# A change to a kernel

A Trainium2 kernel in Tile. Each change is traced through the code before it is run; then its result is given, and at the end why.

## The inputs

From the reference program:

~~~python
D_MODEL = 1024
BATCH = 1
SEQ = 256
DEPTH = 2
DEC_BATCH = 8
DEC_SEQ = 4
PAST_LEN = 256
PAGE_SIZE = 128
N_BRANCH = 4
POOL_GROUPS = 4
POOL_GROUP_W = 64
POOL_W = POOL_GROUPS * POOL_GROUP_W
POOL_WINDOWS = (2, 4, 8, 16)
POOL_STATE = 15
CONF_W = 256
CONF_K = 31
SCONV_W = 256
SCONV_K = 3
N_HEADS = 8
HEAD_DIM = 64
ATT_W = N_HEADS * HEAD_DIM
IDX_HEADS = 4
IDX_DIM = 64
TOPK_MAX = 256
Q_BLOCK = 128
ROPE_THETA = 10000.0
PE_DIM = 256
D_FF = ((8 * D_MODEL + 3 * 256 - 1) // (3 * 256)) * 256
ALPHA = (2 * DEPTH) ** 0.25
BETA = (8 * DEPTH) ** -0.25
LN_EPS = 1e-5
IN_SPLITS = (N_BRANCH * D_MODEL, POOL_W, 2 * CONF_W, 3 * SCONV_W, ATT_W, ATT_W, ATT_W,
             IDX_HEADS * IDX_DIM, IDX_DIM, IDX_HEADS)
IN_COLS = sum(IN_SPLITS)
kernel_name = 'hybrid_pool_conformer_shortconv_dsa_step'
~~~

The reference program's inputs, by name, type and shape:

~~~text
x_prompt: float32 [1, 256, 1024]
x_sample: float32 [8, 4, 1024]
cache_k: float32 [2, 20, 128, 8, 64]
cache_v: float32 [2, 20, 128, 8, 64]
cache_kidx: float32 [2, 20, 128, 64]
state_pool: float32 [2, 8, 15, 256]
state_conv: float32 [2, 8, 30, 256]
state_sconv: float32 [2, 8, 2, 256]
page_table: int32 [8, 2]
p_prompt: float32 [2, 1, 256, 256]
p_sample: float32 [2, 8, 4, 256]
w_in: float32 [2, 1024, 7492]
pool_mix: float32 [2, 4, 64, 64]
pool_scale: float32 [2, 256]
conv_w: float32 [2, 31, 256]
conv_b: float32 [2, 256]
conv_ln_g: float32 [2, 256]
conv_ln_b: float32 [2, 256]
sconv_w: float32 [2, 3, 256]
w_br_pool: float32 [2, 256, 1024]
w_br_conv: float32 [2, 256, 1024]
w_br_sconv: float32 [2, 256, 1024]
w_br_attn: float32 [2, 512, 1024]
w_o: float32 [2, 1024, 1024]
ln1_g: float32 [2, 1024]
ln1_b: float32 [2, 1024]
w_ffn_in: float32 [2, 1024, 5632]
w_ffn_out: float32 [2, 2816, 1024]
w_pe: float32 [2, 256, 1024]
w_pg: float32 [2, 1024, 1024]
ln2_g: float32 [2, 1024]
ln2_b: float32 [2, 1024]
~~~

## The kernel

This version passes the check below. Parts that the changes do not touch are left out, as marked.

~~~python
import math
from contextlib import ExitStack
import numpy as np
import concourse.bass as bass
import concourse.tile as tile
from concourse import mybir
from concourse.bass import ds
F32 = mybir.dt.float32
F32R = mybir.dt.float32r
I32 = mybir.dt.int32
AF = mybir.ActivationFunctionType
OP = mybir.AluOpType
AX = mybir.AxisListType
L = 2
D = 1024
KD = 8
TP = 256
NB = 8
TS = 4
NS = NB * TS
N = TP + NS
H = 8
DH = 64
FF = 2816
KF = FF // 128
PHYS = 20
PG = 128
ALPHA = (2 * L) ** 0.25
EPS = 1e-5
TOP_P = 64
TOP_S = 65
NEG = -3.0e38
MARK = -3.3e38
BIG = -1.0e30
G = 8
C_GATE, C_POOL, C_CONF, C_SC, C_Q, C_K, C_V, C_QI, C_KI = 0, 4096, 4352, 4864, 5632, 6144, 6656, 7168, 7424
CE = 30 + TP + NB * 34
PE_ = 15 + TP + NB * 19
SE = 2 + TP + NB * 6
NTILES = L * (27 * 8 + 32 * 8 + 80 + 64 + 44 * 8 + 176 + 16 + 64)
NGROUPS = NTILES // G
def constants():
    c = {}
    half = 32
    inv = np.float32(10000.0) ** (-np.arange(half, dtype=np.float32) / np.float32(half))
    pos = np.concatenate([np.arange(TP), np.tile(TP + np.arange(TS), NB)]).astype(np.float32)
    ang = (pos[:, None] * inv[None, :]).astype(np.float32)
    cos, sin = np.cos(ang).T, np.sin(ang).T
    c["cos"] = np.tile(cos, (4, 1))
    c["sin"] = np.tile(np.concatenate([-sin, sin]), (2, 1))
    c["ident"] = np.eye(128)
    c["o1024"] = np.full((128, 128), 1.0 / 1024)
    q = np.arange(128)
    tri = q[None, :] > q[:, None]
    c["cbad"] = np.concatenate([np.zeros((128, 128)), tri * 1.0], 1)
    bt = np.arange(NS)
    b_, t_ = bt // TS, bt % TS
    ok = (b_[:, None] == b_[None, :]) & (t_[None, :] <= t_[:, None])
    vb = np.zeros((128, NS))
    vb[:NS] = np.where(ok, 0.0, NEG)
# ... lines 61 to 63 left out
    hs = np.zeros((128, 128))
    hs[:4] = np.arange(4)[:, None] == rh[None, :]
    c["hsel"] = hs
    c["delta"] = ((rb * TS + rt)[:, None] == bt[None, :]) * 1.0
    j, h, t = r // 32, r // 4 % 8, r % 4
    sh = np.zeros((128, 2, 128))
    for f in range(2):
        sh[:NS, f] = bt[:, None] == ((4 * f + j) * TS + t)[None, :]
    c["selh"] = sh.reshape(128, 256)
    c["hmask"] = (h[:, None] == (np.arange(H))[None, :]) * 1.0
    c["sel16"] = ((j * TS + t)[:, None] == np.arange(16)[None, :]) * 1.0
    win = np.array([2, 4, 8, 16])
    w = win[np.stack([r // 64, 2 + r // 64], 1)]
    c["iwin"] = 1.0 / w
    c["icnt"] = (1.0 / np.minimum(w[:, :, None], np.arange(1, 17)[None, None, :])).reshape(128, 32)
    c["eps"] = np.full((128, 1), EPS)
    off, parts = {}, ([], [])
    for k, a in c.items():
        i = 0 if k in ("cos", "sin", "o1024", "eps", "iwin", "icnt") else 1
        off[k] = (i, sum(p.shape[1] for p in parts[i]), a.shape[1])
        parts[i].append(a)
    return [np.concatenate(p, 1).astype(np.float32) for p in parts], off
CONST, COFF = constants()
PAR = {"pool_scale": (0, 2), "conv_b": (2, 2), "cg": (4, 2), "cb": (6, 2), "g1": (8, 8), "b1": (16, 8),
       "g2": (24, 8), "b2": (32, 8), "conv_w": (40, 62), "sconv_w": (102, 6), "mix": (108, 256)}
NPAR = 364
LAG = 3
NWARM = 3
class Task:
    def __init__(self, gen, low):
        self.gen, self.wake, self.done, self.low = gen, 0, False, low
class Builder:
    AHEAD_DMA, AHEAD_HI, AHEAD_LO = 5, 3, 2
    NAX, NB_, NS_ = 4, 14, 9
    def __init__(self, tc, ctx, d):
        self.tc, self.nc, self.d = tc, tc.nc, d
        p = lambda name, **k: ctx.enter_context(tc.tile_pool(name=name, **k))
        self.cst = p("cst", bufs=1)
        self.wp = p("wp", bufs=1)
        self.sb = p("sb", bufs=1)
# ... lines 104 to 112 left out
        self.ax_freed = []
        self.hold = False
    def mm(self):
        return self.ps.tile([128, 512], F32, name="mm", tag="mm", bufs=4)
    def ax(self):
        return self.ps.tile([128, 512], F32, name="ax", tag="ax", bufs=self.NAX)
    def s(self, dt=F32, n=N):
        return self.sb.tile([128, n], dt, name="s", tag="s", bufs=self.NS_)
    def b(self, shape, dt=F32):
        self.b_live += 1
        assert self.b_live <= self.NB_, "no slot"
        return self.sb.tile(shape, dt, name="b", tag="b", bufs=self.NB_)
    def free(self, n=1):
        self.b_live -= n
    def get_b(self, shape, dt=F32):
        while self.b_live >= self.NB_:
            yield 1
        return self.b(shape, dt)
    def drop_ax(self, tick):
        self.ax_live -= sum(n for t, n in self.ax_freed if t <= tick)
        self.ax_freed = [f for f in self.ax_freed if f[0] > tick]
    def get_ax(self, n=1):
        self.drop_ax(self.tick)
        while self.ax_live + n > self.NAX:
            yield 1
            self.drop_ax(self.tick)
        self.ax_live += n
        t = [self.ax() for _ in range(n)]
        return t[0] if n == 1 else t
    def free_ax(self, n=1):
        self.ax_freed.append((self.tick + 1, n))
    def c(self, k):
        i, o, n = COFF[k]
        return self.cts[i][:, o:o + n]
    def par(self, k):
        o, n = PAR[k]
        return self.prm[:, o:o + n]
    def start(self, gen, low=False):
        t = Task(gen, low)
        self.tasks.append(t)
        return t
    def step(self, t):
        try:
            r = next(t.gen)
        except StopIteration:
            t.done = True
            self.tasks.remove(t)
            return
        if isinstance(r, int):
            t.wake = self.tick + r
        else:
            self.left[0] -= r[0]
            self.left[1] -= r[1]
    def side(self):
        self.tick += 1
        for i in range(2):
            self.left[i] = min(self.left[i], 0.0) + self.budget[i]
        while min(self.left) > 0:
            ready = [t for t in self.tasks if t.wake <= self.tick]
            if not ready:
                break
            ready = [t for t in ready if not t.low] or ready
            for t in ready:
                if not t.done and min(self.left) > 0:
                    self.step(t)
    def cost(self, d, a):
        self.left[0] -= d
        self.left[1] -= a
    def finish(self, t):
        n = 0
        while not t.done:
            if t.wake <= self.tick:
                self.step(t)
            else:
                self.tick += 1
                for u in list(self.tasks):
                    if u is not t and u.wake <= self.tick:
                        self.step(u)
            n += 1
            assert n < 3000, "stuck"
    def fetch(self, g, only=0):
        nc = self.nc
        to = [min(g + a, NGROUPS - 1) if only in (0, i + 1) else -1
              for i, a in enumerate((self.AHEAD_DMA, self.AHEAD_HI, self.AHEAD_LO))]
        while self.ndma <= to[0]:
            t = self.wp.tile([128, G * 128], F32, name="wraw", tag="wraw", bufs=4)
            for c in cut(self.ndma):
                nc.sync.dma_start(t[:, c], self.d["w"][self.ndma][:, c])
            self.raw[self.ndma] = t
            self.ndma += 1
        while self.nhi <= to[1]:
            t = self.wp.tile([128, G * 128], F32R, name="whi", tag="whi", bufs=4)
            for c in cut(self.nhi):
                nc.scalar.activation(t[:, c], self.raw[self.nhi][:, c], AF.Copy)
            self.hi[self.nhi] = t
            self.nhi += 1
        while self.nlo <= to[2]:
            t = self.wp.tile([128, G * 128], F32R, name="wlo", tag="wlo", bufs=3)
            raw = self.raw.pop(self.nlo)
            for c in cut(self.nlo):
                nc.vector.tensor_tensor(t[:, c], raw[:, c], self.hi[self.nlo][:, c].bitcast(F32), op=OP.subtract)
            self.lo[self.nlo] = t
            self.nlo += 1
    def W(self, key):
        n = len(self.keys)
        self.keys.append(key)
        g, i = divmod(n, G)
        if i == 0:
            self.hi.pop(g - 1, None)
            self.lo.pop(g - 1, None)
            self.group = g
            self.fetch(g, 1 if self.hold else 0)
            self.side()
        return self.hi[g][:, i * 128:(i + 1) * 128], self.lo[g][:, i * 128:(i + 1) * 128]
    def mm3(self, out, key, rh, rl, first, last):
        wh, wl = self.W(key)
        m = self.nc.tensor.matmul
        m(out, wh, rh, start=first, stop=False)
        m(out, wh, rl, start=False, stop=False)
        m(out, wl, rh, start=False, stop=last)
    def proj(self, name, cols, rh, rl, nk, row0=0, bank=None):
        outs = [(bank or self.mm)() for _ in cols]
        for k in range(nk):
            for o, c in zip(outs, cols):
                self.mm3(o[:, :N], (name, self.l, row0 + k * 128, c), rh[:, k], rl[:, k], k == 0, k == nk - 1)
        return [o[:, :N] for o in outs]
    def outer(self, name, cols, rh, rl, nk):
        outs = []
        def part(k):
            if not outs:
                outs.extend((self.mm if i < 4 else self.ax)()[:, :N] for i in range(len(cols)))
            n, m = 0, self.nc.tensor.matmul
            while n < len(cols):
                now = min(G - len(self.keys) % G, len(cols) - n) if k < nk - 1 else 1
                w = [(outs[i], *self.W((name, self.l, k * 128, cols[i]))) for i in range(n, n + now)]
                for o, wh, wl in w:
                    m(o, wh, rh[:, k], start=k == 0, stop=False)
                for o, wh, wl in w:
                    m(o, wl, rh[:, k], start=False, stop=False)
                for o, wh, wl in w:
                    m(o, wh, rl[:, k], start=False, stop=k == nk - 1)
                n += now
        return outs, part
    def split(self, h, l, src):
        self.nc.scalar.activation(h, src, AF.Copy)
        self.nc.vector.tensor_tensor(l, src, h.bitcast(F32), op=OP.subtract)
    def ln_part(self, k):
        nc, xf = self.nc, self.xf
        if k == 0:
            self.lnt = self.b([128, 4, N])
        elif k == 1:
            nc.gpsimd.tensor_tensor(self.lnt[:, 0], xf[:, 0], xf[:, 1], op=OP.add)
        elif k < 4:
            nc.gpsimd.tensor_tensor(self.lnt[:, 0], self.lnt[:, 0], xf[:, k], op=OP.add)
        else:
            self.sqs.append(k)
    def ln_flush(self, n):
        for k in self.sqs[:n]:
            self.ln_square(k)
        del self.sqs[:n]
    def ln_pivot(self, scale=None):
        nc, xf = self.nc, self.xf
        p = self.ax()[:, :N]
        nc.tensor.matmul(p, self.c("o1024"), self.lnt[:, 0], start=True, stop=True)
        nc.scalar.activation(p, p, AF.Copy, scale=2.0)
        for k in (4, 5, 6, 7):
            if scale:
                nc.vector.scalar_tensor_tensor(xf[:, k], xf[:, k], scale, p, op0=OP.mult, op1=OP.subtract)
            else:
                nc.vector.tensor_tensor(xf[:, k], xf[:, k], p, op=OP.subtract)
        for k in range(4):
            nc.vector.tensor_tensor(xf[:, k], xf[:, k], p, op=OP.subtract)
        self.sqs = [0, 1, 2, 3]
    def ln_square(self, k):
        nc, xf, (sd, sq) = self.nc, self.xf, (self.lnt[:, 1], self.lnt[:, 2])
        if k == 0:
            nc.scalar.activation(sq, xf[:, k], AF.Square)
        elif k < KD - 1:
            t = self.s()
            nc.scalar.activation(t, xf[:, k], AF.Square)
            nc.gpsimd.tensor_tensor(sq, sq, t, op=OP.add)
        else:
            nc.scalar.activation(self.lnt[:, 0], xf[:, k], AF.Square)
        if k == 5:
            nc.vector.tensor_tensor(sd, xf[:, 4], xf[:, 5], op=OP.add)
        elif k == 6:
            nc.vector.tensor_tensor(sd, sd, xf[:, 6], op=OP.add)
    def ln_warm(self, f=AF.Sqrt):
        t = self.sb.tile([128, 1], F32, name="warm", tag="warm", bufs=1)
        self.nc.scalar.activation(t, self.c("eps"), f)
    def ln(self, g, b, after=None, fill={}):
        nc, xf = self.nc, self.xf
        g, b = self.par(g), self.par(b)
        q = N // 4
        st, mu = self.ax(), self.ax()[:, :N]
        m4, s4 = st[:, :q], st[:, q:2 * q]
        o = self.c("o1024")
        def quarters(out, src, first=False, last=False):
            for j in range(4):
                nc.tensor.matmul(out[32 * j:32 * j + 32], o[:, :32], src[:, q * j:q * j + q], start=first, stop=last)
        d, d2, d7, d72 = self.lnt[:, 1], self.lnt[:, 2], xf[:, KD - 1], self.lnt[:, 0]
        self.fetch(self.group, 3)
        out = {}
        if 0 in fill:
            out[0] = fill[0]()
        nc.tensor.matmul(mu, o, d, start=True, stop=False)
        quarters(m4, d, first=True)
        quarters(m4, d7)
        quarters(s4, d2)
        quarters(s4, d72, last=True)
        nc.tensor.matmul(mu, o, d7, start=False, stop=True)
        if 1 in fill:
            out[1] = fill[1]()
        t = [self.sb.tile([128, q], F32, name="q", tag="q", bufs=3) for _ in range(3)]
        nc.scalar.activation(t[0], m4, AF.Square)
        nc.vector.tensor_tensor(t[1], s4, t[0], op=OP.subtract)
        if 0 in fill:
            out[0]()
        nc.scalar.activation(t[2], t[1], AF.Sqrt, bias=self.c("eps"))
        mus = self.lnt[:, 3]
        nc.scalar.activation(mus, mu, AF.Copy)
        self.fetch(self.group - 1, 2)
        nc.vector.reciprocal(t[1], t[2])
        if 1 in fill:
            out[1]()
        rs = self.ax()[:, :N]
        for j in range(4):
            nc.tensor.matmul(rs[:, q * j:q * j + q], self.c("ident")[:, 32 * j:32 * j + 1].to_broadcast([128, 128]),
                             t[1], start=True, stop=True)
        if 2 in fill:
            out[2] = fill[2]()
        nd = 2 if after else 3
        for k in range(nd):
            nc.vector.tensor_tensor(xf[:, k], xf[:, k], mu, op=OP.subtract)
        for k in range(nd, KD):
            nc.gpsimd.tensor_tensor(xf[:, k], xf[:, k], mus, op=OP.subtract)
        ys = {}
        def first(k):
            y = ys[k] = self.s()
            nc.vector.tensor_tensor(y, xf[:, k], rs, op=OP.mult)
            if after:
                nc.scalar.activation(self.xh[:, k], y, AF.Identity, bias=b[:, k:k + 1], scale=g[:, k:k + 1])
        def second(k):
            y = ys.pop(k)
            if not after and k not in (3, 7):
                nc.scalar.activation(xf[:, k], y, AF.Identity, bias=b[:, k:k + 1], scale=g[:, k:k + 1])
            else:
                nc.vector.tensor_scalar(xf[:, k], y, g[:, k:k + 1], b[:, k:k + 1], op0=OP.mult, op1=OP.add)
            if after:
                nc.vector.tensor_tensor(self.xl[:, k], xf[:, k], self.xh[:, k].bitcast(F32), op=OP.subtract)
            elif k in (0, 1, 3, 5, 6, 7):
                c = slice(k - 1 if k in (3, 5) else k, k + 1)
                nc.sync.dma_start(self.d["y"][:, c], xf[:, c])
        first(0)
        if 2 in fill:
            out[2]()
        second(0)
        first(1)
        for k in range(2, KD + 2):
            if k < KD:
                first(k)
            if k <= KD:
                second(k - 1)
            if k == 2:
                self.hold = False
                self.fetch(self.group)
            if after:
# ... lines 380 to 383 left out
    def rope(self, out, ps, rows):
        nc = self.nc
        sw = self.s()
        for a in range(0, rows, 64):
            nc.scalar.activation(sw[a:a + 32], ps[a + 32:a + 64], AF.Copy)
            nc.scalar.activation(sw[a + 32:a + 64], ps[a:a + 32], AF.Copy)
        nc.vector.tensor_tensor(out, ps[:rows], self.c("cos")[:rows], op=OP.mult)
        nc.gpsimd.tensor_tensor(sw[:rows], sw[:rows], self.c("sin")[:rows], op=OP.mult)
        nc.gpsimd.tensor_tensor(out, out, sw[:rows], op=OP.add)
        self.cost(1.0, 1.3)
    def qkv(self, qs):
        nc, l = self.nc, self.l
        x = (self.xh, self.xl, KD)
        qi = self.sb.tile([128, 2, N], F32, name="qi", tag="qi", bufs=1)
        ki = self.sb.tile([128, N], F32, name="ki", tag="ki", bufs=1)
        wi = self.sb.tile([4, N], F32, name="wi", tag="wi", bufs=1)
# ... lines 400 to 404 left out
        self.rope(ki[:64], a, 64)
        nc.scalar.activation(wi, a[64:68], AF.Copy)
        nc.gpsimd.dma_start(self.d["kio"][l], ki[:64])
        self.idx = [self.start(self.index_prompt()), self.start(self.index_sample())]
        for c in range(4):
            self.rope(q[:, c], self.proj("w_in", [C_Q + 128 * c], *x)[0], 128)
        for c in range(4):
            self.rope(k[:, c], self.proj("w_in", [C_K + 128 * c], *x)[0], 128)
        nc.gpsimd.dma_start(self.d["ko"][l], k)
        for c in range(4):
            nc.scalar.activation(v[:, c], self.proj("w_in", [C_V + 128 * c], *x)[0], AF.Copy)
            self.cost(0, 0.3)
        nc.gpsimd.dma_start(self.d["vo"][l], v)
    def seg(self, e, c, st, w):
        return (e[:, c, st:st + TP],
                e[:, c, st + TP:st + TP + NB * w].rearrange("p (b w) -> p b w", b=NB)[:, :, w - TS:w])
    def state(self, name, n):
        e = self.b([128, 2, n + TP + NB * (n + TS)])
        self.nc.gpsimd.memset(e[:, :, :n], 0.0)
        self.nc.sync.dma_start(e[:, :, n + TP:], self.d[name][self.at])
        return e
    def ahead(self, l):
        self.at = l
        self.prm_next = self.sb.tile([128, NPAR], F32, name="prm", tag="prm", bufs=2)
        self.ce = self.state("conv_st", 30)
        self.nc.sync.dma_start(self.prm_next, self.d["par"][l])
    def conf_start(self, l):
        self.l = l
        return self.outer("w_in", [C_CONF + 256, C_CONF, C_CONF + 384, C_CONF + 128, C_QI, C_QI + 128],
                          self.xh, self.xl, KD)
    def conf_proj(self, a):
        nc, l = self.nc, self.l
        ce = self.ce
        for c in range(2):
            t = self.s()
            nc.scalar.activation(t, a[2 * c], AF.Sigmoid)
            ga = a[2 * c + 1]
            p, s = self.seg(ce, c, 30, 34)
            nc.vector.tensor_tensor(p, ga[:, :TP], t[:, :TP], op=OP.mult)
            nc.vector.tensor_tensor(s, bt(ga[:, TP:]), bt(t[:, TP:]), op=OP.mult)
            self.cost(0.5, 0.3)
        nc.gpsimd.dma_start(self.d["convo"][l], ce[:, :, TP:])
    def sconv_proj(self):
        nc, l = self.nc, self.l
# ... lines 449 to 451 left out
        for c in range(2):
            a, = self.proj("w_in", [C_SC + 256 + 128 * c], *x)
            t = self.s()
            nc.scalar.activation(t, a, AF.Copy)
            a, = self.proj("w_in", [C_SC + 512 + 128 * c], *x)
            p, s = self.seg(se, c, 2, 6)
# ... lines 458 to 460 left out
        for c in range(2):
            a, = self.proj("w_in", [C_SC + 128 * c], *x)
            nc.scalar.activation(sb[:, c], a, AF.Copy)
            self.cost(0, 0.3)
        nc.gpsimd.dma_start(self.d["sconvo"][l], se[:, :, TP:])
        self.se, self.sbg = se, sb
    def sconv(self):
# ... lines 468 to 471 left out
        for c in range(2):
            nc.vector.tensor_scalar(cc[c], se[:, c, 0:n], sw[:, 3 * c:3 * c + 1], None, op0=OP.mult)
            yield 0.37, 0
        for i in (1, 2):
# ... lines 476 to 487 left out
    def pool_proj(self):
        nc, l = self.nc, self.l
        x = (self.xh, self.xl, KD)
        pe = self.state("pool_st", 15)
        for c in range(2):
            u, = self.proj("w_in", [C_POOL + 128 * c], *x)
            p, s = self.seg(pe, c, 15, 19)
            nc.scalar.activation(p, u[:, :TP], AF.Copy)
            nc.scalar.activation(s, bt(u[:, TP:]), AF.Copy)
            self.cost(0, 0.5)
        nc.gpsimd.dma_start(self.d["poolo"][l], pe[:, :, TP:])
        self.pe = pe
    def pool(self):
# ... lines 501 to 503 left out
        add = nc.vector.tensor_tensor
# ... lines 505 to 518 left out
        for c in range(2):
            for r0, src in ((0, s1), (64, s2)):
                rr = slice(r0, r0 + 64)
                sp, ss = self.seg(src, c, 15, 19)
                ep, es = self.seg(pe, c, 15, 19)
                t = self.sb.tile([128, 16], F32, name="t16", tag="t16", bufs=2)
# ... lines 525 to 536 left out
        for c in range(2):
            nc.tensor.matmul(aa[c][:, :N], mix[:, 128 * c:128 * (c + 1)], pd[:, c], start=True, stop=True)
        for c in range(2):
            sc = self.par("pool_scale")[:, c:c + 1]
            nc.scalar.activation(o[:, 0, c], aa[c][:, :N], AF.Copy, scale=sc)
            yield 0, 0.4
        yield 1
# ... lines 544 to 550 left out
        self.br["pool"] = (o[:, 0], o[:, 1])
    def parts(self, src):
        o = yield from self.get_b([128, 2, 2, N], F32R)
        for c in range(2):
            self.nc.scalar.activation(o[:, 0, c], src[:, c], AF.Copy)
            yield 0, 0.4
        yield 1
        for c in range(2):
            self.nc.vector.tensor_tensor(o[:, 1, c], src[:, c], o[:, 0, c].bitcast(F32), op=OP.subtract)
            yield 0.4, 0
        self.free()
        return o[:, 0], o[:, 1]
# ... lines 563 to 566 left out
        bias = self.par("conv_b")
# ... lines 568 to 591 left out
        mu, var = yield from self.get_ax(2)
        mu, var = mu[:, :N], var[:, :N]
        for c in range(2):
            nc.tensor.matmul(mu, self.c("o1024"), cv[:, c], start=c == 0, stop=c == 1)
# ... lines 596 to 604 left out
            nc.tensor.matmul(var, self.c("o1024"), sq[c], start=c == 0, stop=c == 1)
        sd = self.s()
        nc.scalar.activation(sd, var, AF.Sqrt, bias=self.c("eps"), scale=4.0)
# ... lines 608 to 610 left out
        rs = self.s()
# ... lines 612 to 629 left out
    def topk(self, sc, rows, n, k):
        nc = self.nc
        sc = sc[:rows, :n]
        for r in range(-(-k // 8)):
            left = min(8, k - 8 * r)
            m = self.sb.tile([128, 8], F32, name="m8", tag="m8", bufs=6)
            nc.vector.max(m[:rows], sc)
            if left < 8:
                nc.vector.memset(m[:rows, left:], 3.3e38)
            yield 0.18 + n / 960, 0
            nc.vector.match_replace(sc, m[:rows], sc, MARK)
            yield 0.18 + n / 960, 0
    def index_prompt(self):
# ... lines 643 to 647 left out
        wp = self.sb.tile([128, 2, 4], F32, name="wp", tag="wp", bufs=1)
        a = yield from self.get_ax()
        for i in range(2):
            nc.tensor.transpose(a[:, 4 * i:4 * i + 4], self.wi[:, 128 * i:128 * (i + 1)], self.c("ident")[:4, :4])
# ... lines 652 to 655 left out
        for i in range(2):
# ... lines 657 to 669 left out
            sc = self.sb.tile([128, 256], F32, name="sc", tag="sc", bufs=2)
# ... lines 671 to 685 left out
    def attn_prompt(self):
        nc = self.nc
        ident = self.c("ident")
        yield 1
        vt = yield from self.get_b([128, 2, 512])
        vs = self.sb.tile([NS, 512], F32, name="vs", tag="vs", bufs=1)
# ... lines 692 to 704 left out
        for i in range(2):
# ... lines 706 to 709 left out
            st = self.sb.tile([128, 3, 8], F32, name="st", tag="st", bufs=2)
# ... lines 711 to 777 left out
    def load_kidx(self):
        nc, l, d = self.nc, self.l, self.d
        self.kx = self.sb.tile([128, 4, 2, 128], F32, name="kv", tag="kv", bufs=4)
# ... lines 781 to 790 left out
    def load_pages(self, which, f):
        nc, l, d = self.nc, self.l, self.d
        rows = slice(PHYS * l, PHYS * (l + 1))
        out = []
        for b in range(4 * f, 4 * f + 4):
            t = self.sb.tile([128, 2, 4, 128], F32, name="kv", tag="kv", bufs=4)
            for g in range(2):
                nc.sync.dma_start(t[:, g].rearrange("p c k -> p (c k)"),
                                  d[which][rows][ds(self.page[2 * b + g], 1)].rearrange("a p k -> p (a k)"))
            out.append(t)
        yield 1
        return out
    def index_sample(self):
# ... lines 804 to 817 left out
        nc.tensor.matmul(a2[:, :NS], self.qibd.rearrange("p g r h t -> p (g r h t)"), self.ki[:, TP:],
                         start=True, stop=True)
        nc.tensor.matmul(a2[:, 64:64 + NS], self.c("hsel")[:4], self.wi[:, TP:], start=True, stop=True)
        rl = self.sb.tile([128, N], F32, name="rls", tag="rls", bufs=1)
        nc.scalar.activation(rl[:, :TP], a[:, :TP], AF.Relu, scale=0.0625)
        nc.scalar.activation(rl[:, TP:], a2[:, :NS], AF.Relu, scale=0.0625)
        yield 0, 0.6
        ws = self.sb.tile([128, NS], F32, name="ws", tag="ws", bufs=1)
# ... lines 826 to 829 left out
        a = yield from self.get_ax()
        nc.tensor.matmul(a[:NS, :N], ws, rl, start=True, stop=True)
        sc = self.sb.tile([NS, N], F32, name="scs", tag="scs", bufs=1)
        nc.scalar.activation(sc[:, :TP], a[:NS, :TP], AF.Copy)
        nc.vector.tensor_tensor(sc[:, TP:], a[:NS, TP:N], self.c("vb")[:NS], op=OP.add)
        self.free_ax()
# ... lines 836 to 840 left out
    def attn_sample(self):
        nc = self.nc
        ident = self.c("ident")
        kt = yield from self.load_pages("ck", 0)
        for c in range(4):
            for s in range(2):
                nc.scalar.activation(self.qbd[64 * s:64 * s + 64, c, :, 2 * c + s],
                                     self.q[64 * s:64 * s + 64, c, TP:].rearrange("p (b t) -> p b t", b=NB), AF.Copy)
                yield 0, 0.22
        while self.sbias is None or "attn" not in self.br:
            yield 1
        dp = self.br["attn"]
        yield 1
        for f in range(2):
# ... lines 855 to 857 left out
            a = yield from self.get_ax()
            nc.tensor.matmul(a[:, :N], self.c("selh")[:NS, 128 * f:128 * (f + 1)], self.sbias,
                             start=True, stop=False)
            for c in range(4):
                nc.tensor.matmul(a[:, TP:N], self.qbd[:, c, 4 * f:4 * f + 4].rearrange("p b h t -> p (b h t)"),
                                 self.k[:, c, TP:], start=False, stop=False)
            for c in range(4):
                for j in range(4):
                    nc.tensor.matmul(a[32 * j:32 * j + 32, :TP],
                                     self.qbd[:, c, 4 * f + j].rearrange("p h t -> p (h t)"),
                                     kt[j][:, :, c], start=False, stop=c == 3)
            yield 1
            st = self.sb.tile([128, 3], F32, name="sts", tag="sts", bufs=2)
            nc.vector.tensor_reduce(st[:, 0:1], a[:, :N], axis=AX.X, op=OP.max)
            yield 0.4, 0
            nc.vector.tensor_scalar(st[:, 0:1], st[:, 0:1], -0.125, None, op0=OP.mult)
            yield 0.1, 0
            vc = yield from self.load_pages("cv", f)
            p = self.sb.tile([128, N], F32, name="rls", tag="rls", bufs=1)
            nc.scalar.activation(p, a[:, :N], AF.Exp, scale=0.125, bias=st[:, 0:1], accum_out=st[:, 1:2])
            self.free_ax()
            yield 0, 0.5
            yield 1
            nc.vector.reciprocal(st[:, 2:3], st[:, 1:2])
            yield 0.1, 0
            a = yield from self.get_ax()
            for kc in range(2):
                nc.tensor.transpose(a[:, 128 * kc:128 * (kc + 1)], p[:, 128 * kc:128 * (kc + 1)], ident)
            nc.tensor.transpose(a[:NS, 256:384], p[:, TP:], ident)
            pt = self.sb.tile([128, 3, 128], F32, name="pst", tag="pst", bufs=1)
            nc.scalar.activation(pt[:, :2], a[:, :256].rearrange("p (k r) -> p k r", k=2), AF.Copy)
            nc.scalar.activation(pt[:NS, 2], a[:NS, 256:384], AF.Copy)
            self.free_ax()
            yield 0, 0.7
            yield 1
            a = yield from self.get_ax()
            nc.tensor.matmul(a, pt[:NS, 2], self.vs, start=True, stop=False)
            for kc in range(2):
                for j in range(4):
                    nc.tensor.matmul(a[32 * j:32 * j + 32], pt[:, kc, 32 * j:32 * j + 32],
                                     vc[j][:, kc].rearrange("p c k -> p (c k)"),
                                     start=False, stop=kc == 1)
            m = yield from self.get_b([128, 512])
            nc.vector.scalar_tensor_tensor(m.rearrange("p (h d) -> p h d", h=H),
                                           a.rearrange("p (h d) -> p h d", h=H), st[:, 2:3],
                                           self.c("hmask")[:, :, None].to_broadcast([128, H, DH]),
                                           op0=OP.mult, op1=OP.mult)
            self.free_ax()
# ... lines 906 to 908 left out
            for c in range(4):
                nc.tensor.matmul(a[:, 16 * c:16 * c + 16], m[:, 128 * c:128 * (c + 1)], self.c("sel16"),
                                 start=True, stop=True)
            self.free()
            w = slice(TP + 16 * f, TP + 16 * f + 16)
            v = a[:, :64].rearrange("p (c t) -> p c t", c=4)
            nc.scalar.activation(dp[0][:, :, w], v, AF.Copy)
            yield 0, 0.25
            yield 1
# ... lines 918 to 921 left out
    def gate(self, i, spare=False):
        for j in range(KD):
            a, = self.proj("w_in", [C_GATE + 1024 * i + 128 * j], self.xh, self.xl, KD)
            g = self.xf[:, j] if spare else self.sb.tile([128, N], F32, name="g", tag="g", bufs=9)
            self.nc.scalar.activation(g, a, AF.Sigmoid)
            self.cost(0, 0.3)
            self.gates[i, j] = g
    def branch(self, i, name, nk, first=False):
        nc = self.nc
        h, l = self.br.pop(name)
        for j in range(KD):
# ... lines 933 to 935 left out
            if first:
                nc.vector.tensor_tensor(self.m[:, j], a, g, op=OP.mult)
            else:
                t = self.s()
                nc.vector.tensor_tensor(t, a, g, op=OP.mult)
                nc.gpsimd.tensor_tensor(self.m[:, j], self.m[:, j], t, op=OP.add)
        self.free(nk // 2)
    def big(self, dt):
        a, b = self.b([128, 4, N], dt), self.b([128, 4, N], dt)
        return Pair(a, b)
    def pe_load(self, l):
        nc = self.nc
        pin = self.b([128, 2, N])
        nc.sync.dma_start(pin, self.d["p"][l])
        self.pr = self.b([128, 2, 2, N], F32R)
        self.split(self.pr[:, 0], self.pr[:, 1], pin)
        self.free()
    def pe_proj(self, l, js, bank=None):
        aa = []
        for j in js:
            a = (bank or self.mm)()[:, :N]
            for k in range(2):
                self.mm3(a, ("w_pe", l, 128 * k, 128 * j), self.pr[:, 0, k], self.pr[:, 1, k], k == 0, k == 1)
            aa.append(a)
        def out():
            for j, a in zip(js, aa):
                self.nc.scalar.activation(self.pp[j // 4][:, j % 4], a, AF.Copy)
        return out
    def layer(self, l, outs):
        nc, d = self.nc, self.d
        self.prm = self.prm_next
        self.br, self.gates, self.sbias, self.bad = {}, {}, None, {}
        self.conf_proj(outs[:4])
        conv = self.start(self.conv(), low=True)
        self.qkv(outs[4:])
        attn = [self.start(self.attn_prompt()), self.start(self.attn_sample())]
# ... lines 972 to 974 left out
        pool = self.start(self.pool())
        self.gate(0, spare=True)
        self.gate(2)
        self.m = self.sb.tile([128, KD, N], F32, name="m", tag="m", bufs=1)
        self.finish(pool)
        self.branch(0, "pool", 2, first=True)
        self.finish(sconv)
        self.branch(2, "sconv", 2)
        self.gate(1, spare=True)
        self.gate(3)
        for t in self.idx + attn:
# ... lines 986 to 991 left out
        self.mh, self.ml = self.big(F32R), self.big(F32R)
        outs, part = self.outer("w_o", [128 * j for j in range(4)], self.mh, self.ml, KD)
        h, lo = self.br.pop("conv")
        if l == 0:
            self.pp = {0: self.b([128, 4, N])}
            self.pe_proj(l, [0, 1, 2, 3])()
        def lower(j, t):
            nc.vector.tensor_tensor(self.ml[:, j], t, self.mh[:, j].bitcast(F32), op=OP.subtract)
        t = None
        for j in range(KD):
            a = self.ax()[:, :N]
            for k in range(2):
                self.mm3(a, ("w_br_conv", l, 128 * k, 128 * j), h[:, k], lo[:, k], k == 0, k == 1)
            u, t = t, a
            nc.vector.tensor_tensor(t, t, self.gates.pop((1, j)), op=OP.mult)
            if j:
                lower(j - 1, u)
            nc.vector.tensor_tensor(t, t, self.m[:, j], op=OP.add)
            nc.scalar.activation(self.mh[:, j], t, AF.Copy)
            if j > LAG - 1:
                part(j - LAG)
        lower(KD - 1, t)
        self.free()
        for j in range(KD - LAG, KD):
            part(j)
        for j in range(KD):
            nc.gpsimd.tensor_tensor(self.xf[:, j], self.xh[:, j].bitcast(F32), self.xl[:, j].bitcast(F32), op=OP.add)
        for j in range(4):
            nc.vector.scalar_tensor_tensor(self.xf[:, j], self.xf[:, j], ALPHA, outs[j], op0=OP.mult, op1=OP.add)
            self.ln_part(j)
        for j in range(4, KD):
            self.hold = j == 7
            a, = self.proj("w_o", [128 * j], self.mh, self.ml, KD)
            if j == 4:
                self.ln_pivot(ALPHA)
                self.ln_warm()
            nc.vector.tensor_tensor(self.xf[:, j], self.xf[:, j], a, op=OP.add)
            self.ln_part(j)
            self.ln_flush((2, 4, 1, 1)[j - 4])
        self.free(4)
        self.pp[1] = self.sb.tile([128, 4, N], F32, name="m", tag="m", bufs=1)
        outs, part = self.outer("w_ffn_in", [c + 128 * i for i in range(3) for c in (0, FF)], self.xh, self.xl, KD)
        self.ln("g1", "b1", part, {1: lambda: self.pe_proj(l, [4, 5]), 2: lambda: self.pe_proj(l, [6, 7])})
        self.free()
        hid = {}
        def swiglu(first, pairs):
            ts = [self.s() for _ in pairs]
            for t, (hg, hu) in zip(ts, pairs):
                nc.scalar.activation(t, hg, AF.Sigmoid)
            for t, (hg, hu) in zip(ts, pairs):
                nc.vector.tensor_tensor(t, t, hg, op=OP.mult)
            for i, (t, (hg, hu)) in enumerate(zip(ts, pairs), first):
                nc.vector.tensor_tensor(t, t, hu, op=OP.mult)
                if i % 2 == 0:
                    hid[i] = self.b([128, 2, 2, N], F32R)
                h = hid[i - i % 2]
                hid[i] = h
                nc.scalar.activation(h[:, 0, i % 2], t, AF.Copy)
            for i, t in enumerate(ts, first):
                h = hid[i]
                nc.vector.tensor_tensor(h[:, 1, i % 2], t, h[:, 0, i % 2].bitcast(F32), op=OP.subtract)
        swiglu(0, [outs[2 * i:2 * i + 2] for i in range(3)])
        for i in range(3, KF):
            bank = self.ax if i == 3 else None
            swiglu(i, [[self.proj("w_ffn_in", [c + 128 * i], self.xh, self.xl, KD, bank=bank)[0] for c in (0, FF)]])
        for j in range(KD):
            a = self.mm()[:, :N]
            for k in range(KF):
                self.mm3(a, ("w_ffn_out", l, 128 * k, 128 * j), hid[k][:, 0, k % 2], hid[k][:, 1, k % 2], k == 0, k == KF - 1)
            nc.vector.scalar_tensor_tensor(self.xf[:, j], self.xf[:, j], ALPHA, a, op0=OP.mult, op1=OP.add)
            self.split(self.xh[:, j], self.xl[:, j], self.xf[:, j])
        self.free(KF // 2)
        if l + 1 < L:
            self.pe_load(l + 1)
        def gated(j, a):
            nc.scalar.activation(a, a, AF.Sigmoid)
            if j in (5, 6):
                self.ln_flush(3)
            elif j == 7:
                self.ln_warm()
            nc.vector.tensor_tensor(a, a, self.pp[j // 4][:, j % 4], op=OP.mult)
            nc.vector.tensor_tensor(self.xf[:, j], self.xf[:, j], a, op=OP.add)
            self.ln_part(j)
            if j >= 6:
                self.ln_flush(1)
        for j, a in enumerate(self.proj("w_pg", [128 * j for j in range(2)], self.xh, self.xl, KD)):
            gated(j, a)
        for j in range(2, KD):
            self.hold = j >= 7
            a, = self.proj("w_pg", [128 * j], self.xh, self.xl, KD)
            if j == 4:
                self.ln_pivot()
            gated(j, a)
        if l + 1 < L:
            self.free()
            self.pp = {0: self.b([128, 4, N])}
            self.ahead(l + 1)
            outs, part = self.conf_start(l + 1)
            self.ln("g2", "b2", part, {0: lambda: self.pe_proj(l + 1, [0]), 1: lambda: self.pe_proj(l + 1, [1, 2]),
                                       2: lambda: self.pe_proj(l + 1, [3])})
            self.free()
            return outs
        self.ln("g2", "b2")
    def run(self):
        nc, d = self.nc, self.d
        self.xf = self.cst.tile([128, KD, N], F32, name="xf")
        self.xh = self.cst.tile([128, KD, N], F32R, name="xh")
        self.xl = self.cst.tile([128, KD, N], F32R, name="xl")
        zero = self.s()
        nc.vector.memset(zero, 0.0)
        warm = self.ax()[:, :N]
        for _ in range(NWARM):
            nc.tensor.matmul(warm, zero[:, :128], zero, start=True, stop=True)
        ks = [slice(0, 1), slice(1, 2), slice(2, 4), slice(4, 6), slice(6, 8)]
        for i, k in enumerate(ks):
            nc.sync.dma_start(self.xf[:, k], d["x"][:, k])
            if i != 1:
                self.fetch(max(i - 1, 0) - self.AHEAD_DMA, 1)
        outs, part = self.conf_start(0)
        self.hold = True
        for i, k in enumerate(ks):
            if i != 1:
                self.fetch(max(i - 1, 0) - self.AHEAD_HI, 2)
            nc.vector.tensor_copy(self.xh[:, k], self.xf[:, k])
            nc.vector.tensor_tensor(self.xl[:, k], self.xf[:, k], self.xh[:, k].bitcast(F32), op=OP.subtract)
            if i != 1:
                self.fetch(max(i - 1, 0) - self.AHEAD_LO, 3)
            for j in ((0,), (), (1,), (2, 3), ())[i]:
                part(j)
        self.hold = False
        self.cts = {}
        for i in range(2):
            self.cts[i] = self.cst.tile([128, CONST[i].shape[1]], F32, name=f"const{i}")
        nc.sync.dma_start(self.cts[0], d["const0"])
        self.pt = self.cst.tile([1, 2 * NB], I32, name="pt")
        nc.sync.dma_start(self.pt, d["page"])
        self.ahead(0)
        self.page = {}
        self.qbd = self.cst.tile([128, 4, NB, H, TS], F32, name="qbd")
        nc.gpsimd.memset(self.qbd, 0.0)
        self.qibd = self.cst.tile([128, 4, 2, 4, TS], F32, name="qibd")
        nc.gpsimd.memset(self.qibd, 0.0)
        for k in range(4, KD):
            part(k)
        nc.sync.dma_start(self.cts[1], d["const1"])
        for l in range(L):
            outs = self.layer(l, outs)
        assert len(self.keys) == NTILES, (len(self.keys), NTILES)
def bt(a):
    return a.rearrange("p (b t) -> p b t", b=NB)
def cut(g):
    n = G * 128
    return [slice(0, n // 2), slice(n // 2, n)] if g == 0 else [slice(0, n)]
class Pair:
    def __init__(self, a, b):
        self.t = a, b
    def __getitem__(self, i):
        k = i[1]
        return self.t[k // 4][:, k % 4]
INS = {
    "x": (128, KD, N), "w": (NGROUPS, 128, G * 128), "const0": CONST[0].shape, "const1": CONST[1].shape, "par": (L, 128, NPAR),
    "ck": (L * PHYS, 128, 512), "cv": (L * PHYS, 128, 512), "kidx": (L * PHYS, 64, 128), "p": (L, 128, 2, N),
    "conv_st": (L, 128, 2, NB * 34), "pool_st": (L, 128, 2, NB * 19), "sconv_st": (L, 128, 2, NB * 6),
    "page": (1, 2 * NB),
}
OUTS = {
    "y": (128, KD, N), "ko": (L, 128, 4, N), "vo": (L, 128, 4, N), "kio": (L, 64, N),
    "poolo": (L, 128, 2, PE_ - TP), "convo": (L, 128, 2, CE - TP), "sconvo": (L, 128, 2, SE - TP),
}
def build():
    import concourse.bacc as bacc
    nc = bacc.Bacc("TRN2", target_bir_lowering=False, num_devices=1)
    d = {}
    for name, shape in INS.items():
        dt = I32 if name == "page" else F32
        d[name] = nc.dram_tensor(f"in_{name}_dram", shape, dt, kind="ExternalInput").ap()
    for name, shape in OUTS.items():
        d[name] = nc.dram_tensor(f"out_{name}_dram", shape, F32, kind="ExternalOutput").ap()
# ... lines 1170 to 1173 left out
def feature_major(a):
    t, f = a.shape
    return np.ascontiguousarray(a.T.reshape(f // 128, 128, t).transpose(1, 0, 2))
def tokens(p, s):
    return np.concatenate([p.reshape(-1, p.shape[-1]), s.reshape(-1, s.shape[-1])])
def lay_out(inp, keys):
# ... lines 1180 to 1190 left out
    def put(k, v):
        o, n = PAR[k]
        par[:, :, o:o + n] = v
    col = lambda v: v.reshape(L, -1, 128).transpose(0, 2, 1)
    for k, v in (("pool_scale", "pool_scale"), ("conv_b", "conv_b"), ("cg", "conv_ln_g"), ("cb", "conv_ln_b"),
                 ("g1", "ln1_g"), ("b1", "ln1_b"), ("g2", "ln2_g"), ("b2", "ln2_b")):
        put(k, col(inp[v]))
    taps = lambda v: v.reshape(L, v.shape[1], 2, 128).transpose(0, 3, 2, 1).reshape(L, 128, -1)
    put("conv_w", taps(inp["conv_w"]))
    put("sconv_w", taps(inp["sconv_w"]))
# ... lines 1201 to 1210 left out
    def ext(state, n):
        e = np.zeros((L, 128, 2, NB, n + TS), f)
        e[..., :n] = state.reshape(L, NB, n, 2, 128).transpose(0, 4, 3, 1, 2)
        return e.reshape(L, 128, 2, NB * (n + TS))
    a["conv_st"] = ext(inp["state_conv"], 30)
    a["pool_st"] = ext(inp["state_pool"], 15)
    a["sconv_st"] = ext(inp["state_sconv"], 2)
    a["page"] = inp["page_table"].astype(np.int32, copy=False).reshape(1, 2 * NB)
    for k, shape in INS.items():
        assert a[k].shape == shape, (k, a[k].shape, shape)
    return {f"in_{k}_dram": v for k, v in a.items()}
def collect(o):
    tm = lambda a: np.ascontiguousarray(a.transpose(*range(a.ndim - 3), -1, -2, -3)).reshape(*a.shape[:-3], a.shape[-1], -1)
    y = tm(o["y"])
    k, v = tm(o["ko"]), tm(o["vo"])
    ki = np.ascontiguousarray(o["kio"].transpose(0, 2, 1))
    heads = lambda a, s, t: np.ascontiguousarray(a).reshape(L, s, t, H, DH)
    out = [y[:TP].reshape(1, TP, D), y[TP:].reshape(NB, TS, D)]
    out += [heads(k[:, :TP], 1, TP), heads(v[:, :TP], 1, TP), ki[:, :TP].reshape(L, 1, TP, DH)]
# ... lines 1230 to 1235 left out
def kernel(**inputs):
    from concourse.bass_utils import run_bass_kernel_spmd as _run
    nc, keys = build()
    r = _run(nc, [lay_out(inputs, keys)], core_ids=[0])
    return collect({k: r.results[0][f"out_{k}_dram"] for k in OUTS})
~~~

## The check

Each version is built for the chip and then run in the instruction-level simulator with its race detector on. The run must end, and the outputs must be finite and agree with the reference within bounds. A version can fail by a data race, a semaphore race, a deadlock, NaN or inf, wrong values, a read of memory that it has not written, or a refusal by the build. The simulator fills memory that was never written with NaN and refuses most reads of bytes that still belong to an earlier tile. Tile gives a tile its slot at its first write; tiles of one tag take their slots in the order in which the code first writes them, while other ready work may be reordered; a deadlock over slots is found when the kernel is built. The race detector takes semaphore waits and drains, with what follows from them, as order. Queue order serves between TensorE's matmuls and transposes, except in the row-tile case below; on another engine it does not order a compute instruction's write after an earlier compute instruction's read, whatever the distance. It also counts as data races, when nothing orders them, two engines on one PSUM bank and 32-partition quadrant, reads included; two matmuls from different row tiles of one tiling mode into one bank and quadrant; and two Pool instructions in which different Q7 cores both read or both write the same 16 partitions, the cores being counted from each operand's start partition. A wait on an engine's compute instruction covers its earlier compute instructions. Most reads of SBUF or PSUM bytes last written under another tensor's name are refused, padding included.

## Change 1, to the kernel above

~~~diff
--- before.py
+++ after.py
@@ -260,10 +260,10 @@
         nc, xf = self.nc, self.xf
         if k == 0:
             self.lnt = self.b([128, 4, N])
-        elif k == 1:
-            nc.gpsimd.tensor_tensor(self.lnt[:, 0], xf[:, 0], xf[:, 1], op=OP.add)
+            self.half = self.s(F32R)
         elif k < 4:
-            nc.gpsimd.tensor_tensor(self.lnt[:, 0], self.lnt[:, 0], xf[:, k], op=OP.add)
+            nc.gpsimd.tensor_tensor(self.half if k == 3 else self.lnt[:, 0], self.lnt[:, 0] if k > 1 else xf[:, 0],
+                                    xf[:, k], op=OP.add)
         else:
             self.sqs.append(k)
     def ln_flush(self, n):
@@ -273,8 +273,7 @@
     def ln_pivot(self, scale=None):
         nc, xf = self.nc, self.xf
         p = self.ax()[:, :N]
-        nc.tensor.matmul(p, self.c("o1024"), self.lnt[:, 0], start=True, stop=True)
-        nc.scalar.activation(p, p, AF.Copy, scale=2.0)
+        nc.tensor.matmul(p, self.o512, self.half, start=True, stop=True)
         for k in (4, 5, 6, 7):
             if scale:
                 nc.vector.scalar_tensor_tensor(xf[:, k], xf[:, k], scale, p, op0=OP.mult, op1=OP.subtract)
@@ -292,7 +291,7 @@
             nc.scalar.activation(t, xf[:, k], AF.Square)
             nc.gpsimd.tensor_tensor(sq, sq, t, op=OP.add)
         else:
-            nc.scalar.activation(self.lnt[:, 0], xf[:, k], AF.Square)
+            nc.vector.tensor_tensor(self.lnt[:, 0], xf[:, k], xf[:, k], op=OP.mult)
         if k == 5:
             nc.vector.tensor_tensor(sd, xf[:, 4], xf[:, 5], op=OP.add)
         elif k == 6:
@@ -313,34 +312,40 @@
         d, d2, d7, d72 = self.lnt[:, 1], self.lnt[:, 2], xf[:, KD - 1], self.lnt[:, 0]
         self.fetch(self.group, 3)
         out = {}
-        if 0 in fill:
-            out[0] = fill[0]()
-        nc.tensor.matmul(mu, o, d, start=True, stop=False)
+        def emit(i):
+            if i in fill:
+                out[i] = fill[i]()
+        def spread(out, src):
+            for j in range(4):
+                r = slice(32 * j, 32 * j + 32)
+                nc.tensor.matmul(out[:, q * j:q * j + q], self.c("ident")[r, 32 * j:32 * j + 1].to_broadcast([32, 128]),
+                                 src[r], start=True, stop=True)
+        emit(0)
         quarters(m4, d, first=True)
         quarters(m4, d7)
         quarters(s4, d2)
         quarters(s4, d72, last=True)
-        nc.tensor.matmul(mu, o, d7, start=False, stop=True)
-        if 1 in fill:
-            out[1] = fill[1]()
+        emit(1)
         t = [self.sb.tile([128, q], F32, name="q", tag="q", bufs=3) for _ in range(3)]
+        nc.vector.tensor_copy(t[2], m4)
         nc.scalar.activation(t[0], m4, AF.Square)
         nc.vector.tensor_tensor(t[1], s4, t[0], op=OP.subtract)
+        spread(mu, t[2])
         if 0 in fill:
             out[0]()
-        nc.scalar.activation(t[2], t[1], AF.Sqrt, bias=self.c("eps"))
+        nc.scalar.activation(t[0], t[1], AF.Sqrt, bias=self.c("eps"))
         mus = self.lnt[:, 3]
         nc.scalar.activation(mus, mu, AF.Copy)
         self.fetch(self.group - 1, 2)
-        nc.vector.reciprocal(t[1], t[2])
+        nc.vector.reciprocal(t[1], t[0])
+        emit(3)
         if 1 in fill:
             out[1]()
         rs = self.ax()[:, :N]
-        for j in range(4):
-            nc.tensor.matmul(rs[:, q * j:q * j + q], self.c("ident")[:, 32 * j:32 * j + 1].to_broadcast([128, 128]),
-                             t[1], start=True, stop=True)
-        if 2 in fill:
-            out[2] = fill[2]()
+        spread(rs, t[1])
+        if 3 in fill:
+            out[3]()
+        emit(2)
         nd = 2 if after else 3
         for k in range(nd):
             nc.vector.tensor_tensor(xf[:, k], xf[:, k], mu, op=OP.subtract)
@@ -1031,7 +1036,8 @@
         self.free(4)
         self.pp[1] = self.sb.tile([128, 4, N], F32, name="m", tag="m", bufs=1)
         outs, part = self.outer("w_ffn_in", [c + 128 * i for i in range(3) for c in (0, FF)], self.xh, self.xl, KD)
-        self.ln("g1", "b1", part, {1: lambda: self.pe_proj(l, [4, 5]), 2: lambda: self.pe_proj(l, [6, 7])})
+        self.ln("g1", "b1", part, {1: lambda: self.pe_proj(l, [4]), 3: lambda: self.pe_proj(l, [5]),
+                                           2: lambda: self.pe_proj(l, [6, 7])})
         self.free()
         hid = {}
         def swiglu(first, pairs):
@@ -1087,8 +1093,8 @@
             self.pp = {0: self.b([128, 4, N])}
             self.ahead(l + 1)
             outs, part = self.conf_start(l + 1)
-            self.ln("g2", "b2", part, {0: lambda: self.pe_proj(l + 1, [0]), 1: lambda: self.pe_proj(l + 1, [1, 2]),
-                                       2: lambda: self.pe_proj(l + 1, [3])})
+            self.ln("g2", "b2", part, {0: lambda: self.pe_proj(l + 1, [0]), 1: lambda: self.pe_proj(l + 1, [1]),
+                                       3: lambda: self.pe_proj(l + 1, [2]), 2: lambda: self.pe_proj(l + 1, [3])})
             self.free()
             return outs
         self.ln("g2", "b2")
@@ -1134,6 +1140,8 @@
         for k in range(4, KD):
             part(k)
         nc.sync.dma_start(self.cts[1], d["const1"])
+        self.o512 = self.cst.tile([128, 128], F32R, name="o512")
+        nc.gpsimd.tensor_scalar(self.o512, self.c("o1024"), 2.0, None, op0=OP.mult)
         for l in range(L):
             outs = self.layer(l, outs)
         assert len(self.keys) == NTILES, (len(self.keys), NTILES)
~~~

### Trace

1. Hunks in order.
- `ln_part`: takes `self.half = self.s(F32R)` (tag "s", 9 slots) at k == 0; the k == 3 Pool add writes `half` instead of `lnt[:, 0]`.
- `ln_pivot`: matmul operands become `o512` and `half`, both F32R, into an "ax" bank `p`; the ScalarE doubling of `p` goes.
- `ln_square`: the k == 7 square into `lnt[:, 0]` moves from ScalarE to VectorE.
- `ln`: new `emit` and `spread`; the two full-width `mu` matmuls go; `mu` comes from `spread(mu, t[2])` and `rs` from `spread(rs, t[1])`, with 32-partition operands; a VectorE copy of `m4` into `t[2]`; Sqrt writes `t[0]`; fill key 3 is new. Touches "ax" banks `st`, `mu`, `rs`, tag "q", tag "mm".
- First `self.ln` call: `pe_proj` split as [4], [5], [6, 7].
- Second `self.ln` call: split as [0], [1], [2], [3].
- `run`: new `o512` [128, 128] F32R in `cst`, written by Pool.

2. `ln_part` by hand. k = 1: `lnt[:, 0] = xf0 + xf1`. k = 2: `lnt[:, 0] += xf2`. k = 3: `half = lnt[:, 0] + xf3`. All 128 partitions and 288 columns of `half` are written before `ln_pivot` reads it at j == 4. Does the "s" tile overstay its slot? Between its write at j = 3 and that read only `proj` runs, on tag "mm"; the "s" tiles of `ln_square` come after. The slot is released in time.

3. `o512`. The line `nc.gpsimd.tensor_scalar(self.o512, self.c("o1024"), 2.0, ...)` reads `cts[0]`, loaded earlier in `run`, and stands before the layer loop, so it precedes the first `ln_pivot`. The value is 2/1024 = 1/512, the same factor as the old matmul followed by `scale=2.0`. Both operands are SBUF and start at partition 0, so each Q7 core keeps its own 16 partitions. Whether Pool may write an F32R output the Trainium skill does not say; this stays open as a possible refusal by the build. It adds 512 bytes a partition, so no space sum is formed.

4. Pivot. `p` is subtracted from all eight `xf[:, k]` alike, so any rounding in `half` shifts a token's features equally and the later mean removes it. With the ScalarE write gone, the readers of `p` are VectorE only, each waiting on the matmul. The wait that went with the removed line was ScalarE on TensorE for bank `p`.

5. The k == 7 square on VectorE overwrites `lnt[:, 0]`, last read by the Pool add at k = 3. That is a write after a read within one tile, which Tile tracks. Both inputs are `xf[:, 7]` from partition 0, so the two SBUF inputs start in one quadrant. Its neighbour `xf[:, 7] += a` is a read-after-write on the same tile and gets a wait.

6. `quarters`, with q = 288 / 4 = 72. `m4 = st[:, :72]`, `s4 = st[:, 72:144]`. For j = 0..3 the output is partitions 32j..32j+31 and both operands start at partition 0 with 128 rows: four column tiles of one row tile. Quadrant j of `m4` ends with the mean of tokens 72j..72j+71, from `d` and `d7`. `start=True` is given once per quadrant, and `s4` finds its bits clear. Removing the `mu` matmuls, which wrote another bank, changes nothing here.

7. Bank `st` readers. `nc.vector.tensor_copy(t[2], m4)`, then `nc.scalar.activation(t[0], m4, AF.Square)`, then the VectorE subtract reading `s4`. Do VectorE and ScalarE meet on the bank? All three go through the one tile `st`, and Tile serializes two engines on one bank within a tensor; the subtract also waits on `t[0]`. The first writes on tag "q" are now `t[2]`, `t[0]`, `t[1]`: three tiles, three slots, so no slot cycle. Sqrt overwrites `t[0]` after the subtract read it, and it reads `t[1]`, so it waits on that subtract.

8. `spread(mu, t[2])` by hand. `r = slice(32 * j, 32 * j + 32)`; stationary `ident[r, 32j:32j+1]` broadcast to [32, 128]; moving `src[r]`, [32, 72].
- j = 0: operands at partitions 0–31, output `mu[:, 0:72]`, bytes 0–287.
- j = 1: partitions 32–63, output columns 72–143, bytes 288–575.
- j = 2: partitions 64–95, columns 144–215.
- j = 3: partitions 96–127, columns 216–287, ending at byte 1151 of 2048.
The arithmetic holds: row 32j of the identity picks `src[32j, :]` and copies it to all 128 output partitions, which gives the mean of tokens 72j onward. Each matmul writes its own columns once, so the repeated `start=True` clears bits but loses no data.

9. Which tile of the array does each matmul use? The Trainium skill, "TensorE: Matmul & The Clock Gate", states that the row position follows the start partition of `lhsT` and `rhs`, at 0, 32, 64 or 96, and that 32-row matmuls in distinct row groups run concurrently, starting a few nanoseconds apart. So j = 0..3 are four row tiles of one 32 × 128 tiling mode. All four write the same tile `mu`, one bank, on all four quadrants. The old loop for `rs` used `ident[:, 32j:32j+1]` with [128, 128] and the whole of `t[1]`: one row tile at partition 0, where queue order served.

10. Does anything order j = 0 against j = 1? The loop holds only the four matmuls, back to back on TensorE. All four depend on the same write of `t[2]`, so one wait before j = 0 satisfies them all. Their column ranges are disjoint, and Tile gives two TensorE instructions queue order only. The Trainium skill, "PSUM — Partial Sum Buffer", says that different row tiles may not access one bank at the same time, that software must synchronize them, and that such writes were measured to raise the collision error; it also says a different address in the same bank and quadrant still collides. The check counts exactly this pair as a data race. No line closes it, and it arises on every schedule, at the first `ln` of layer 0.

11. `spread(rs, t[1])` has the same four row tiles into the one bank `rs`, a second race later in the same call. `emit(3)` puts `pe_proj` matmuls before it, not between its members.

12. Fills. First call: `emit(1)` gives [4], `emit(3)` gives [5], `emit(2)` gives [6, 7]; second call: [0], [1], [2], [3]. The key order and count match the old lists, 2 tiles per j, so the `NTILES` assertion holds. Each `out[i]()` is called after its `emit(i)`. `out[1]()` follows `emit(3)`, so two "mm" tiles are live there, as with the old [4, 5]; `out[3]()` precedes `emit(2)`. The tiles of `outer` are first written only in `part`, and the lines that call `part` are left out. The last call has an empty `fill`, and every `emit` does nothing.

13. Weighing. Values, slots and first reads trace clean. A refusal of the Pool write to F32R, or of the broadcast [32, 128] operand, would come first but is only possible; partition 96 is among the legal row positions. The row-tile collision in `spread(mu, t[2])` is certain once the kernel builds. The forecast is a data race on the PSUM bank of `mu`, between the j = 0 and j = 1 matmuls in the first layer norm.

Verdict before the run: it fails with a data race (chance of passing: 5 in 100).

### Result

The version failed with a data race.

~~~text
PsumBankConflict: PSUM bank conflict (core 0): PE WRITE(ax_3697) and the earlier PE WRITE(ax_3697) both use PSUM bank 0, partitions 0-31, and nothing orders them: the earlier instruction is PE instruction #2072 and engine PE is only synchronized with PE instructions through #2065. PSUM collision: two Tensor Engine matmuls from different row tiles (stationary operands at SBUF partitions 0 and 32, tiling mode 32x128) write the same PSUM bank quadrant (partitions 0-127 and 0-127) without ordering. The PE array runs different row tiles of one tiling mode concurrently; on trn2 this is NRT error 1004 (PSUM_COLLISION) at 4 or more fp32 columns per matmul and silently wrong sums at 1-2 columns.
Prior Instruction I-3731 :  PE Matmult wait:S[DVE_49]>=403 out=[dt.float32@ax_3697_set:[[512, 128], [1, 72]]] in=[dt.float32@q_3727_set:[[72, 32], [1, 72]], dt.float32@const1_207_set:[[856, 32], [0, 128]]] start_tensor_calc=True stop_tensor_calc=True tile_size=(32, 128) tile_position=(0, 0) 
Current Instruction I-3732 :  PE Matmult out=[dt.float32@ax_3697_set+72:[[512, 128], [1, 72]]] in=[dt.float32@q_3727_set+2304:[[72, 32], [1, 72]], dt.float32@const1_207_set+27424:[[856, 32], [0, 128]]] start_tensor_calc=True stop_tensor_calc=True tile_size=(32, 128) tile_position=(32, 0) 
~~~

## Trying a fix

Step 10 found this fault: `ax_3697` is the `mu` bank, `q_3727` is `t[2]`, and I-3731 and I-3732 are `j = 0` and `j = 1` at row positions 0 and 32. Full-height operands restore one row tile, and cure step 11's `rs` too.

~~~diff
--- before.py
+++ after.py
@@ -318,7 +318,6 @@
         def spread(out, src):
             for j in range(4):
-                r = slice(32 * j, 32 * j + 32)
-                nc.tensor.matmul(out[:, q * j:q * j + q], self.c("ident")[r, 32 * j:32 * j + 1].to_broadcast([32, 128]),
-                                 src[r], start=True, stop=True)
+                nc.tensor.matmul(out[:, q * j:q * j + q], self.c("ident")[:, 32 * j:32 * j + 1].to_broadcast([128, 128]),
+                                 src, start=True, stop=True)
         emit(0)
         quarters(m4, d, first=True)
~~~

All four matmuls of each `spread` now use 128 rows from partition 0, so queue order serves, as in the old `rs` loop. The identity column still picks row `32 * j`; the other rows of `t[2]` and `t[1]` are written and finite, so they add zero. No tile or slot is added. The remaining risk is a fault after the first layer norm that the race hid, such as one in the split fills or the rounding of `half`; neither traces as wrong. Chance of passing: 90 in 100.

The patched version passed the check.

The run confirms the patch: both `spread` calls now read 128 rows from partition 0, and no fault showed behind the race; the patched version was not run on a chip. It cures the fault by leaving one row tile that queue order serves. It gives up the 32-row operands and the overlap of their row groups, and keeps the rest of the change. No hunk was tested alone.

## Why change 1 failed

The rule is the one on the PSUM page that step 10 cites: different row tiles may not use one bank at once, and software must order them. Before the change the `rs` loop read 128 rows from partition 0, one row tile in queue order, and `mu` came from full-height matmuls. By that page a chip would be harmed too: 72 columns is above the 4 from which it reports error 1004; no chip run was made.

The trace in hindsight. The forecast before the first run was right, by the real cause; steps 9 and 10 decided it. One claim of step 4 is false, though it played no part in this failure: the later mean does not remove all of a rounding error in `half`. `sd` sums `xf[:, 4]` to `xf[:, 6]` and `d7` adds `xf[:, 7]`, so the mean takes the first four chunks as summing to zero, and half of an error in `p` stays in the result. The remark before the second run that the rounding of `half` does not trace as wrong rested on that claim. The pass shows that the outputs stay within bounds all the same. The failing run already settles the doubts of steps 3 and 13: the build accepted the Pool write to `o512` and the [32, 128] broadcast. The second race, of step 11, was never reported, since the run stopped at the first; the patch removes both. Step 12 rested on the left-out calls of `part`. The patched version keeps the new fill split, the copy into `t[2]` and `mu` through `spread`, so its pass bears them out together.

To carry over. When a change slices matmul operands to fewer partitions that start at different row positions, the matmuls are different row tiles. Check whether they are of one tiling mode and write one PSUM bank and quadrant: there neither disjoint columns nor TensorE queue order keeps them apart, while a semaphore wait between them or a PSUM tile for each row tile does.
